# A change to a kernel

A Trainium2 kernel in raw Bass. Each change is traced through the code before it is run; then its result is given, and at the end why.

## The inputs

From the reference program:

~~~python
D_MODEL = 1024
BATCH = 1
SEQ = 128
DEPTH = 4
DEC_BATCH = 1
DEC_SEQ = 256
PAST_LEN = 128
GRID_W = 64
N_MIXERS = 4
N_LAYERS_POOL = (DEPTH + 3) // 4
N_LAYERS_SSD = (DEPTH + 2) // 4
N_LAYERS_CONV = (DEPTH + 1) // 4
N_LAYERS_ATTN = DEPTH // 4
N_MOD = 6
EPS = 1e-6
POOL_WINDOWS = (2, 4, 8, 16)
POOL_GROUP = D_MODEL // len(POOL_WINDOWS)
SSD_D_INNER = 2 * D_MODEL
SSD_HEAD_DIM = 64
SSD_HEADS = SSD_D_INNER // SSD_HEAD_DIM
SSD_GROUPS = 8
SSD_STATE = 128
SSD_CONV = 3
SSD_CHUNK = 128
SSD_GN = SSD_GROUPS * SSD_STATE
SSD_CONV_DIM = SSD_D_INNER + 2 * SSD_GN
SSD_IN_DIM = SSD_D_INNER + SSD_CONV_DIM + 2 * SSD_HEADS
CONF_KERNEL = 31
ATTN_HEADS = 8
ATTN_KV_HEADS = 2
ATTN_HEAD_DIM = 128
ROPE_THETA = 10000.0
Q_BLOCK = 128
FFN_DIM = 2816
FFN_CONV = 3
kernel_name = 'hybrid_diffusion_prefix_trunk_step'
~~~

The reference program's inputs, by name, type and shape:

~~~text
x_prompt: float32 [1, 128, 1024]
x_sample: float32 [1, 256, 1024]
state_ssd: float32 [1, 1, 2, 32, 64, 128]
cache_k: float32 [1, 1, 128, 2, 128]
cache_v: float32 [1, 1, 128, 2, 128]
c: float32 [1, 1024]
c_ctx: float32 [1024]
w_mod: float32 [4, 1024, 6144]
b_mod: float32 [4, 6144]
norm_g: float32 [4, 4, 1024]
pool_w: float32 [1, 4, 256, 256]
pool_scale: float32 [1, 1024]
ssd_w_in: float32 [1, 1024, 6208]
ssd_conv_w: float32 [1, 3, 4096]
ssd_conv_b: float32 [1, 4096]
ssd_dt_bias: float32 [1, 2, 32]
ssd_a_log: float32 [1, 2, 32]
ssd_d: float32 [1, 2, 32]
ssd_norm_g: float32 [1, 2048]
ssd_w_out: float32 [1, 2048, 1024]
conf_w_in: float32 [1, 1024, 2048]
conf_b_in: float32 [1, 2048]
conf_dw: float32 [1, 31, 1024]
conf_dw_b: float32 [1, 1024]
conf_ln_g: float32 [1, 1024]
conf_ln_b: float32 [1, 1024]
conf_w_out: float32 [1, 1024, 1024]
conf_b_out: float32 [1, 1024]
attn_w_qkv: float32 [1, 1024, 1536]
attn_q_g: float32 [1, 128]
attn_k_g: float32 [1, 128]
attn_w_o: float32 [1, 1024, 1024]
ffn_w_in: float32 [4, 1024, 5632]
ffn_dw: float32 [4, 3, 5632]
ffn_dw_b: float32 [4, 5632]
ffn_w_out: float32 [4, 2816, 1024]
~~~

## The kernel

This version passes the check below. Parts that the changes do not touch are left out, as marked.

~~~python
from contextlib import ExitStack
import numpy as np
import concourse.bass as bass
from concourse import mybir
F32 = mybir.dt.float32
F32R = mybir.dt.float32r
BF16 = mybir.dt.bfloat16
ALU = mybir.AluOpType
ACT = mybir.ActivationFunctionType
AX = mybir.AxisListType
P = 128
D = 1024
KD = D // P
CTX, LAT = 128, 256
LAT0 = CTX + 1
COLS = CTX + 1 + LAT + 1
AT = [0, LAT0, LAT0 + P]
# ... lines 18 to 20 left out
DEPTH = 4
# ... lines 22 to 27 left out
INNER = 2048
SSD_HEADS, HEAD = 32, 64
GROUPS, STATE = 8, 128
HPG = SSD_HEADS // GROUPS
GW = HPG * HEAD
KI = INNER // P
CONV_TILES = KI + 2 * GROUPS
# ... lines 35 to 40 stand in the diff
CGAP = REACH + CTX + REACH + 1 + LAT + REACH
# ... lines 42 to 49 left out
C_DWB, C_LNG, C_LNB, C_ALL = (C_BIN + k * KD for k in (2, 3, 4, 5))
AH, AKV, AD = 8, 2, 128
REP = AH // AKV
PAST = 128
# ... lines 54 to 58 left out
A_COS, A_SIN, A_PERM, A_G, A_V, A_ALL = 0, LAT, 2 * LAT, 2 * LAT + AD, 2 * LAT + AD + 2, 2 * LAT + AD + 2 + AKV * AD
SLOTS = 4
WIDE = 1024
# ... lines 62 to 74 left out
class Linear:
    def __init__(self, name, chunks, width=WIDE):
        self.name, self.chunks, self.width = name, chunks, width
def plan():
# ... lines 79 to 85 stand in the diff
        if l == 3:
            order += [Linear("qk", QK), Linear("v", 2), Linear("attn_out", KD)]
        order += [Linear(f"ffn_in{l}", FFN_TILES), Linear(f"ffn_out{l}", KF)]
# ... lines 89 to 91 left out
        s.n0, s.conv0 = n, conv
# ... lines 93 to 100 left out
def mod_plan():
    total = 6 * DEPTH
    phases = [list(range(START_VECTORS))]
    while phases[-1][-1] + 1 < total:
        first = phases[-1][-1] + 1
        phases.append(list(range(first, min(first + END_VECTORS, total))))
    slot, uses, before, last, count = [], [], [], {}, {}
# ... lines 108 to 116 left out
def build_trunk(nc, a, out):
    lin, order, owner, dve_at = plan()
    phases, mod_slot, mod_uses, mod_before = mod_plan()
    chunks = len(owner)
    with ExitStack() as ctx:
        def sb(name, shape, dt=F32, stack=ctx):
            return stack.enter_context(nc.sbuf_tensor(name, shape, dt))
        def sem(name):
            return ctx.enter_context(nc.semaphore(name))
        x = sb("x", [P, 3, D])
        h_hi = sb("h_hi", [P, KD, COLS], F32R)
        h_lo = sb("h_lo", [P, KD, COLS], F32R)
# ... lines 129 to 131 left out
        w_hi = sb("w_hi", [P, SLOTS, WIDE], F32R)
        w_lo = sb("w_lo", [P, SLOTS, WIDE], F32R)
        mod_raw = sb("mod_raw", [P, 2, 2 * D])
        gb = sb("gb", [P, 2, D])
        rowc = sb("rowc", [P, D])
        junk = sb("junk", [P, D], BF16)
        ident = sb("ident", [P, P])
        ones = sb("ones", [P, P])
        tri = sb("tri", [P, 2, P])
# ... lines 141 to 183 left out
        with ExitStack() as part:
            zt = sb("zt", [P, KI, COLS], F32, part)
            xbc = sb("xbc", [P, CONV_TILES, COLS], F32, part)
            state0 = sb("state0", [P, 2, 2, GW], F32, part)
# ... lines 188 to 194 stand in the diff
            y_lo = sb("y_lo", [P, KI, COLS], F32R, part)
# ... lines 196 to 206 left out
        with ExitStack() as part:
# ... lines 208 to 218 left out
            row_max = sb("row_max", [P, 2], F32, part)
# ... lines 220 to 225 stand in the diff
        flat_gb = gb[:, :, :].rearrange("p s n -> p (s n)")
        flat_wk = wk[:, :, :].rearrange("p s n -> p (s n)")
# ... lines 228 to 236 stand in the diff
        to_end = flat_stage[:, 512:704].rearrange("p (c h) -> p c h", c=3)
        full_decay = flat_stage[:, 704:896].rearrange("p (c h) -> p c h", c=3)
        state1 = by_dir(flat_stage[:, 896:1408])
        cb_mask = by_dir(flat_stage[:, 1408:1664])
        dt_columns = flat_stage[0:NDT, 1408:1408 + COLS]
# ... lines 242 to 246 left out
        pair = [ctx.enter_context(nc.psum_tensor(f"pair{i}", [P, 1024], F32)) for i in range(4)]
        def bank(i):
            return pair[i // 2][:, i % 2 * 512:(i % 2 + 1) * 512]
# ... lines 250 to 255 left out
        def tile_bank(j):
            return bank((j + 2) % 4)
# ... lines 258 to 267 left out
        w_used = sem("w_used")
        mod_loaded = [sem(f"mod_loaded{i}") for i in range(MOD_SLOTS)]
        mod_used = sem("mod_used")
# ... lines 271 to 284 left out
        weighed = sem("weighed")
# ... lines 286 to 292 left out
        h_lo_dve = sem("h_lo_dve")
# ... lines 294 to 299 left out
        conv_done = sem("conv_done")
# ... lines 301 to 304 left out
        evac = sem("evac")
# ... lines 306 to 308 left out
        dt_pe = sem("dt_pe")
        dt_act = sem("dt_act")
# ... lines 311 to 320 stand in the diff
        s_xend = sem("s_xend")
        s_cs = sem("s_cs")
        s_state = sem("s_state")
        s_taken = sem("s_taken")
        s_y = sem("s_y")
# ... lines 326 to 331 stand in the diff
        y_hi_ready = sem("y_hi_ready")
# ... lines 333 to 379 left out
        att_lo = sem("att_lo")
# ... lines 381 to 387 stand in the diff
            return s.width if s.name.startswith("conf") else s.width // 2
        def event(t, c):
            return 3 * t + c
# ... lines 391 to 395 left out
        def wait_out(engine, t, c):
            if c < 2:
                engine.wait_ge(out_done, 2 * t + c + 1)
            else:
                engine.wait_ge(w_used, lin[OUT[t]].n0 + lin[OUT[t]].chunks)
        def steps():
            for g in range(GROUPS):
# ... lines 403 to 408 stand in the diff
            return [(0, 1), (0,), (1,)][c]
# ... lines 410 to 415 left out
        def end_pieces(t):
            return range(first_piece(t + 1), first_piece(t + 1) + MOD_PIECES * len(phases[t + 1])) if t < 7 else range(0)
# ... lines 418 to 435 left out
            def did(self, ins):
                ins.then_inc(self.sem, 1)
                self.n += 1
                return self.n
            def wait(self, n=None):
                self.engine.wait_ge(self.sem, self.n if n is None else n)
        @block.sync
        def _(sp):
# ... lines 444 to 450 left out
            def load_to(n):
                while done[0] < n:
                    m = done[0]
                    s = owner[m]
                    if m >= SLOTS:
                        sp.wait_ge(w_low_pool, m - SLOTS + 1)
                        sp.wait_ge(w_low_dve, dve_at[m - SLOTS])
                    sp.dma_start(raw[:, m % SLOTS, 0:s.width], a[s.name][m - s.n0]).then_inc(w_loaded[m % SLOTS], 16)
                    done[0] += 1
# ... lines 460 to 495 left out
            sp.wait_ge(rows_ready, 3)
# ... lines 497 to 515 stand in the diff
                sp.wait_ge(s_out, 3 * GROUPS)
            def g_read(i):
                return (MOD_BYTES * (i + 1) - 1) // (8 * COLS)
            for n, s in enumerate(order[1:], 1):
# ... lines 520 to 526 left out
                elif s.name.startswith("ffn_out"):
                    l = int(s.name[-1])
                    t = 2 * l + 1
                    for k in range(s.chunks):
                        load_to(s.n0 + k + 1)
                        if t < 7:
# ... lines 533 to 535 left out
                            for i in range(6):
                                if k == min(g_read(i) + 7, KF - 1):
                                    sp.wait_ge(w_used, s.n0 + g_read(i) + 1)
                                    load_ends(t, 2 + i)
# ... lines 540 to 548 stand in the diff
                    sp.wait_ge(w_used, s.n0 + 6)
                    load_ends(2, 2, 7)
                    load_to(s.n0 + 15)
                    sp.wait_ge(y_lo_ready, KI)
                    load_ends(2, 4, 5, 6)
                    load_to(s.n0 + s.chunks)
                    sp.wait_ge(w_used, s.n0 + 11)
                    load_ends(2, 3, 8)
                    load_to(order[n + 1].n0 + SLOTS)
                    load_ends(2, *range(MOD_SLOTS, 12))
                elif s.name == "conf_in":
# ... lines 560 to 595 left out
        def _(pool):
            done = [0]
            def low_to(n):
                while done[0] < min(n, chunks):
                    m = done[0]
                    w = low_split(owner[m])
                    pool.wait_ge(w_rounded, m + 1)
                    pool.tensor_tensor(w_lo[:, m % SLOTS, 0:w], raw[:, m % SLOTS, 0:w],
                                       w_hi[:, m % SLOTS, 0:w].bitcast(F32), ALU.subtract).then_inc(w_low_pool, 1)
                    done[0] += 1
# ... lines 606 to 626 left out
            for d in range(2):
                sign = -1 if d else 1
# ... lines 629 to 635 stand in the diff
                        pool.wait_ge(s_state, u)
                    for d in state_dirs(c):
                        h0 = d * SSD_HEADS + g * HPG
                        ins = pool.tensor_tensor(x_end[:, d, :].rearrange("p (h q) -> p h q", h=HPG), xt,
# ... lines 640 to 642 left out
                    if u >= SCAN_SLOTS:
                        pool.wait_ge(s_y, u - SCAN_SLOTS + 1)
                    for d in range(2):
                        h0 = d * SSD_HEADS + g * HPG
                        pool.tensor_tensor(x_dt[u % SCAN_SLOTS][:, d, :].rearrange("p (h q) -> p h q", h=HPG), xt,
# ... lines 648 to 655 stand in the diff
                                [P, HPG, P]), ALU.mult).then_inc(s_cs, 1)
# ... lines 657 to 664 stand in the diff
                        pool.tensor_tensor(ssd_sum, ssd_sq[:, 0, :], ssd_sq[:, 1, :], ALU.add).then_inc(y_sq_added, 1)
                    elif m:
                        pool.wait_ge(y_sq_added, m - 1)
                        pool.tensor_tensor(ssd_sum, ssd_sum, ssd_sq[:, m % 4, :], ALU.add).then_inc(y_sq_added, 1)
# ... lines 669 to 695 left out
            def rope_pool():
                n0 = lin["qk"].n0
                pool.wait_ge(attn_loaded, 32)
                for i, t in enumerate(QK_ORDER):
                    low_to(n0 + i + 5)
                    pool.wait_ge(qk_normed, i + 1)
                    to = q_turned[:, t, :] if t < AH else k_all[:, t - AH, PAST:]
                    pool.tensor_tensor(to, qkv[:, t, LAT0:LAT0 + LAT], attn_tab[:, A_COS:A_COS + LAT],
                                       ALU.mult).then_inc(qk_cos, 1)
            low_to(lin["pool"].n0 + 2)
# ... lines 706 to 717 stand in the diff
                    low_to(lin["conf_out"].n0 + KD)
# ... lines 719 to 727 left out
        def _(act):
            done = [0]
            def round_to(n):
                while done[0] < min(n, chunks):
                    m = done[0]
                    w = owner[m].width
                    act.wait_ge(w_loaded[m % SLOTS], 16 * (m // SLOTS + 1))
                    if m >= SLOTS:
                        act.wait_ge(w_used, m - SLOTS + 1)
                    act.activation(w_hi[:, m % SLOTS, 0:w], raw[:, m % SLOTS, 0:w], ACT.Copy).then_inc(w_rounded, 1)
                    done[0] += 1
# ... lines 739 to 806 left out
            def ffn_in(l):
                s = lin[f"ffn_in{l}"]
                p0 = l * PAIRS
                for j in range(FFN_TILES):
# ... lines 811 to 815 left out
                    act.activation(acc[:, j % 4, :], tile_bank(j)[:, 0:COLS], ACT.Identity, scale=taps[:, l, j, 1:2],
                                   bias=taps[:, l, j, 3:4]).then_inc(acc_ready, 1)
# ... lines 818 to 825 left out
            def ssd_conv():
                s = lin["ssd_conv"]
                for j in range(CONV_TILES):
                    act.wait_ge(w_used, s.n0 + j + 1)
                    act.activation(xbc[:, j, :], tile_bank(j)[:, 0:COLS], ACT.Identity, scale=ssd_taps[:, j, 1:2],
                                   bias=ssd_taps[:, j, 3:4]).then_inc(acc_ready, 1)
# ... lines 832 to 834 left out
                    if j:
                        act.wait_ge(conv_done, s.conv0 + j)
# ... lines 837 to 858 stand in the diff
                        act.wait_ge(s_state, u - 1)
# ... lines 860 to 897 stand in the diff
            def conf_mix():
                s = lin["conf_in"]
                act.wait_ge(conf_loaded, 16)
                act.activation(tap_hi[:, :], conf_tab[:, CONV_DVE * TAPS31:KD * TAPS31], ACT.Copy).then_inc(tap_hi_ready, 1)
# ... lines 902 to 1022 left out
            for k in range(KD):
                act.wait_ge(pooled, k + 1)
                act.activation(h_hi[:, k, :], bank(6 + k % 2)[:, 0:COLS], ACT.Copy).then_inc(pooled_hi, 1)
            transition(0, lin["ffn_in0"].n0)
# ... lines 1027 to 1038 stand in the diff
                    round_to(lin["conf_out"].n0 + KD)
# ... lines 1040 to 1062 left out
        def _(vec):
# ... lines 1064 to 1066 left out
            def low_to(n):
                while done[0] < min(n, chunks):
                    m = done[0]
                    s = owner[m]
                    w0, w1 = low_split(s), s.width
                    if w0 < w1:
                        vec.wait_ge(w_rounded, m + 1)
                        vec.tensor_tensor(w_lo[:, m % SLOTS, w0:w1], raw[:, m % SLOTS, w0:w1],
                                          w_hi[:, m % SLOTS, w0:w1].bitcast(F32), ALU.subtract).then_inc(w_low_dve, 1)
                    done[0] += 1
# ... lines 1077 to 1204 left out
            def ssd_conv():
                s = lin["ssd_conv"]
                for j in range(CONV_TILES):
# ... lines 1208 to 1210 left out
                    vec.scalar_tensor_tensor(out=xbc[:, j, 1:COLS], in0=b[:, 0:COLS - 1], scalar=ssd_taps[:, j, 0:1],
                                             in1=xbc[:, j, 1:COLS], op0=ALU.mult, op1=ALU.add).then_inc(tap_first, 1)
                    vec.wait_ge(tap_first, c + 1)
# ... lines 1214 to 1220 stand in the diff
                    n[0] += 1
                    ins.then_inc(z_dt, 1)
                    vec.wait_ge(z_dt, n[0])
                r, v, mag, e, q = (rowc[:, j * 192:(j + 1) * 192] for j in range(5))
                v3 = v.rearrange("p (c h) -> p c h", c=3)
                vec.wait_ge(dt_pe, 1)
                link(vec.tensor_tensor(v3, bank(6)[:, 0:192].rearrange("p (c h) -> p c h", c=3),
                                       dt_rows[:, 0, :].unsqueeze(1).broadcast_to([P, 3, NDT]), ALU.add))
                link(vec.tensor_scalar(mag, v, -1.0, None, ALU.mult))
                link(vec.tensor_tensor(mag, mag, v, ALU.max))
                vec.wait_ge(dt_act, 2)
                link(vec.tensor_scalar(r, e, 2.0, None, ALU.add))
                link(vec.reciprocal(r, r))
                link(vec.tensor_tensor(r, r, e, ALU.mult))
                link(vec.tensor_tensor(mag, r, r, ALU.mult))
                link(vec.tensor_scalar(q, mag, 1.0 / 15, None, ALU.mult))
                for k in (13, 11, 9, 7, 5, 3):
                    link(vec.scalar_tensor_tensor(out=q, in0=q, scalar=1.0 / k, in1=mag, op0=ALU.add, op1=ALU.mult))
                link(vec.scalar_tensor_tensor(out=q, in0=q, scalar=1.0, in1=r, op0=ALU.add, op1=ALU.mult))
                link(vec.tensor_scalar(v, v, 0.0, None, ALU.max))
                flat_dt = dtv[:, :, :].rearrange("p c h -> p (c h)")
                link(vec.scalar_tensor_tensor(out=flat_dt, in0=q, scalar=2.0, in1=v, op0=ALU.mult, op1=ALU.add))
# ... lines 1243 to 1254 stand in the diff
                link(vec.tensor_tensor(to_end, to_end, dtv[:, :, :], ALU.mult))
                assert n[0] == DT_DVE
            def scan_dve():
# ... lines 1258 to 1260 left out
                def output(g, c, u):
                    vec.wait_ge(s_y, u + 1)
                    c0 = AT[c]
                    for t in range(2):
                        k = 2 * g + t
                        ins = vec.scalar_tensor_tensor(
# ... lines 1267 to 1272 left out
                def take_state(g, c, u):
# ... lines 1274 to 1285 left out
                    n = ch.did(vec.tensor_tensor(
                        state1[:, d, :].rearrange("p (h q) -> p h q", h=HPG),
                        state0[:, g % 2, d, :].rearrange("p (h q) -> p h q", h=HPG),
                        full_decay[:, c, h0:h0 + HPG].unsqueeze(2).broadcast_to([P, HPG, HEAD]), ALU.mult))
# ... lines 1290 to 1295 stand in the diff
                    vec.wait_ge(s_copied, u + 1)
                    if u:
# ... lines 1298 to 1325 stand in the diff
            def ssd_end():
                n0 = lin["ssd_out"].n0
                vec.wait_ge(s_out, 3 * GROUPS)
                vec.wait_ge(s_y, 3 * GROUPS)
                def y_low(m):
                    vec.wait_ge(y_hi_ready, m + 1)
                    vec.scalar_tensor_tensor(out=y_lo[:, m, :], in0=xbc[:, m, :], scalar=ssd_cols[:, 2, m:m + 1],
# ... lines 1333 to 1343 stand in the diff
            def conf_mix():
# ... lines 1345 to 1368 left out
                for m in range(KD + 2):
                    if m < KD:
                        vec.tensor_tensor(convolved[:, m, :], convolved[:, m, :], ln_inv, ALU.mult).then_inc(ln_scaled, 1)
                    if m >= 2:
                        t = m - 2
                        vec.wait_ge(mid_hi, t + 1)
                        for c0, w, k in STREAMS:
                            ins = vec.tensor_tensor(h_lo[:, t, c0:c0 + w],
# ... lines 1377 to 1469 left out
            for l in range(DEPTH):
                if l == 1:
# ... lines 1472 to 1480 stand in the diff
                    low_to(lin["conf_out"].n0 + KD)
# ... lines 1482 to 1496 left out
        def _(ten):
            def chunk_ready(n):
                ten.wait_ge(w_low_pool, n + 1)
                ten.wait_ge(w_low_dve, dve_at[n])
            def mod_piece(p):
# ... lines 1502 to 1507 left out
                for k in range(2):
                    for q in range(4):
                        ins = ten.matmul(to[32 * q:32 * q + 32, :], cond32[:, 2 * j + k, :], w[:, k, :, q, :],
                                         start=j == 0 and k == 0, stop=j == MOD_PIECES - 1 and k == 1,
                                         skip_group_check=True)
# ... lines 1513 to 1521 left out
            def turn_unit(t, c):
# ... lines 1523 to 1527 left out
                for k in range(KD):
# ... lines 1529 to 1540 stand in the diff
                ten.wait_ge(h_lo_dve, event(t, c) + 1)
            def fill(t, first, last):
                ten.wait_ge(weighed, event(t, 0) + 1)
# ... lines 1544 to 1557 left out
            def out_part(hi, lo, k, n, c, first, last):
                cols = slice(AT[c], AT[c] + P)
# ... lines 1560 to 1602 left out
            def ffn_out(l):
                s = lin[f"ffn_in{l}"]
                def free(c):
                    if c < 2:
                        ten.wait_ge(conv_done, s.conv0 + FFN_TILES - 2 * c)
# ... lines 1608 to 1626 stand in the diff
                        ten.wait_ge(s_out, u - 1)
                    ten.wait_ge(s_w, 2 * u + 2)
                    ten.wait_ge(s_xdt, 2 * u + 2)
                    if c:
                        ten.wait_ge(s_cs, 2 * v + 2)
                        ten.wait_ge(s_taken, 3 * g + 3)
                        ten.wait_ge(state_loaded[g % 2], 16 * (g // 2 + 1))
                    b = bank(4 + u % 2)
                    for h in range(HPG):
                        o = b[HEAD * (h % 2):HEAD * (h % 2 + 1), h // 2 * P:(h // 2 + 1) * P]
                        hs, ws = slice(h * HEAD, (h + 1) * HEAD), slice(h * P, (h + 1) * P)
                        terms = [(x_dt[u % SCAN_SLOTS][:, d, hs], decay[u % SCAN_SLOTS][:, d, ws]) for d in range(2)]
                        if c:
                            for d in range(2):
                                st = state0[:, g % 2, d, hs] if d == c - 1 else state1[:, d, hs]
                                terms.append((st, c_scaled[v % 2][:, d, ws]))
                        for n, (lhs, rhs) in enumerate(terms):
                            ins = ten.matmul(o, lhs, rhs, start=n == 0, stop=n == len(terms) - 1)
                    ins.then_inc(s_y, 1)
# ... lines 1646 to 1656 left out
                for g, c, u, v in steps():
# ... lines 1658 to 1661 left out
                    cols = slice(c0, c0 + P)
                    ten.transpose(b[:, 0:P], xbc[:, KI + g, cols], ident[:, :])
                    for t in range(2):
# ... lines 1665 to 1703 stand in the diff
                def ready(k):
                    ten.wait_ge(y_lo_ready, k + 1)
                    if k == KI - TAIL:
                        ten.wait_ge(y_sq_added, KI - 1)
                        for c in range(3):
                            ins = ten.matmul(bank(6)[:, c:c + 1], ssd_sum[:, AT[c]:AT[c] + P], ones[:, 0:1], start=True,
                                             stop=True, skip_group_check=True)
                        ins.then_inc(y_sum, 1)
# ... lines 1712 to 1718 stand in the diff
                in_start(3)
# ... lines 1720 to 1723 left out
                for t in range(CONV_PE):
# ... lines 1725 to 1728 left out
                    for k in range(TAPS31):
                        ten.wait_ge(diag_ready, t * TAPS31 + k + 1)
                        first, last = k == 0, k == TAPS31 - 1
# ... lines 1732 to 1992 left out
    state = np.ascontiguousarray(np.asarray(r["out_state"]).transpose(1, 2, 0)).reshape(1, 1, 2, SSD_HEADS, HEAD, STATE)
# ... lines 1994 to 1996 left out
~~~

## The check

Each version is built for the chip and then run in the instruction-level simulator with its race detector on. The run must end, and the outputs must be finite and agree with the reference within bounds. A version can fail by a data race, a semaphore race, a deadlock, NaN or inf, wrong values, a read of memory that it has not written, or a refusal by the build. The simulator fills memory that was never written with NaN and refuses most reads of bytes that still belong to an earlier tile.

## Change 1, to the kernel above

~~~diff
--- before.py
+++ after.py
@@ -35,6 +35,9 @@
 NDT = 2 * SSD_HEADS
 SCAN_LAG = 2
 SCAN_SLOTS = SCAN_LAG + 1
+SEG_SLOTS = 4
+Z_FIRST = 6
+Z_STEPS = 22
 DT_DVE = 20
 TAPS31 = 31
 REACH = TAPS31 // 2
@@ -79,7 +82,7 @@
     order = [Linear("pool", 2)]
     for l in range(DEPTH):
         if l == 1:
-            order += [Linear("ssd_conv", CONV_TILES), Linear("ssd_z", KI), Linear("ssd_dt", 1, KD * NDT),
+            order += [Linear("ssd_conv", CONV_TILES), Linear("ssd_dt", 1, KD * NDT), Linear("ssd_z", KI),
                       Linear("ssd_out", KI)]
         if l == 2:
             order += [Linear("conf_in", 2 * KD), Linear("conf_out", KD)]
@@ -188,7 +191,6 @@
             dtv = sb("dtv", [P, 3, NDT], F32, part)
             adt = sb("adt", [P, 3, NDT], F32, part)
             neg_cum = sb("neg_cum", [P, 3, NDT], F32, part)
-            back_cum = sb("back_cum", [P, 3, SSD_HEADS], F32, part)
         with ExitStack() as part:
             y_hi = sb("y_hi", [P, KI, COLS], F32R, part)
             sb("y_between", [P, KI, COLS], F32, part)
@@ -220,6 +222,7 @@
             neg_max = sb("neg_max", [P, 2], F32, part)
             row_sum = sb("row_sum", [P, 2], F32, part)
             inv_sum = sb("inv_sum", [P, 2], F32, part)
+        cum_dram = nc.dram_tensor("cum_dram", [2, 3, 2, GROUPS, HPG, P], F32, kind="Internal").ap()
         rows_dram = nc.dram_tensor("rows_dram", [2 + 2 * DEPTH, 16 * P], F32, kind="Internal").ap()
         g_hi, g_lo = g[:, :, 0, :], g[:, :, 1, :]
         flat_mod = mod_raw[:, :, :].rearrange("p s n -> p (s n)")
@@ -228,9 +231,10 @@
         flat_stage = stage[:, :, :, :].rearrange("p s k n -> p (s k n)")
         def by_dir(ap):
             return ap.rearrange("p (d n) -> p d n", d=2)
-        decay = [by_dir(flat_mod[:, k * 1024:(k + 1) * 1024]) for k in range(SCAN_SLOTS)]
-        c_scaled = [by_dir(flat_mod[:, 3072:4096]), by_dir(flat_gb[:, 1024:2048])]
-        turned = flat_gb[:, 0:1024].rearrange("p (u n) -> p u n", u=2)
+        decay = [by_dir(flat_mod[:, k * 1024:(k + 1) * 1024]) for k in range(SEG_SLOTS)]
+        c_scaled = [by_dir(flat_gb[:, k * 1024:(k + 1) * 1024]) for k in range(2)]
+        turned = rowc[:, :].rearrange("p (u n) -> p u n", u=2)
+        cum_rows = flat_wk[0:NDT, 0:2 * 3 * P].rearrange("p (k c n) -> p k c n", k=2, c=3)
         x_dt = [by_dir(flat_wk[:, k * 512:(k + 1) * 512]) for k in range(SCAN_SLOTS)]
         x_end = by_dir(flat_wk[:, 1536:2048])
         state_new = by_dir(flat_stage[:, 0:512])
@@ -311,10 +315,12 @@
         xbc_ready = sem("xbc_ready")
         s_turned = sem("s_turned")
         s_copied = sem("s_copied")
-        s_cum = sem("s_cum")
-        s_cexp = sem("s_cexp")
         s_seg = sem("s_seg")
-        s_seg_back = sem("s_seg_back")
+        s_least = sem("s_least")
+        cum_ready = sem("cum_ready")
+        cum_stored = sem("cum_stored")
+        seg_loaded = [sem(f"seg_loaded{i}") for i in range(SEG_SLOTS)]
+        rise_loaded = [sem(f"rise_loaded{i}") for i in range(2)]
         s_exp = sem("s_exp")
         s_w = sem("s_w")
         s_xdt = sem("s_xdt")
@@ -326,6 +332,7 @@
         s_out = sem("s_out")
         state_loaded = [sem(f"state_loaded{i}") for i in range(2)]
         state_stored = sem("state_stored")
+        z_silu = sem("z_silu")
         yz_ready = sem("yz_ready")
         y_sq_ready = sem("y_sq_ready")
         y_sq_added = sem("y_sq_added")
@@ -381,7 +388,7 @@
         block = ctx.enter_context(nc.Block())
         CONSTS = 6
         LOADS0 = 16 * 9
-        EVAC_Z, EVAC_DT = 0, KI
+        EVAC_DT, EVAC_Z = 0, 1
         EVAC_CONF = KI + 1
         EVAC_QK = EVAC_CONF + 2 * KD
         def low_split(s):
@@ -403,6 +410,10 @@
                 for c in range(3):
                     yield g, c, 3 * g + c, 2 * g + c - 1
         ALL_STEPS = list(steps())
+        def z_made(u):
+            return divmod(Z_FIRST * KD + min((KI - Z_FIRST) * KD, (KI - Z_FIRST) * KD * (u + 1) // Z_STEPS), KD)
+        def z_bank(m):
+            return bank((2, 3, 7)[m % 3])
         def latent_step(v):
             return 3 * (v // 2) + 1 + v % 2
         def state_dirs(c):
@@ -497,19 +508,32 @@
             load_ends(0, *range(START_SLOTS, MOD_SLOTS))
             load_to(lin["ffn_in0"].n0 + SLOTS)
             load_ends(0, *range(MOD_SLOTS, 12))
+            def heads_rows(kind, c, g):
+                return cum_dram[kind, c, :, g, :, :].rearrange("d h n -> d (h n)").unsqueeze(0).broadcast_to([P, 2, HPG * P])
             def scan_traffic():
-                for g in range(GROUPS):
-                    if g >= 2:
-                        sp.wait_ge(s_y, 3 * (g - 2) + 3)
-                        sp.wait_ge(s_taken, 3 * (g - 2) + 3)
+                z0 = lin["ssd_z"].n0
+                load_to(z0 + SLOTS + Z_FIRST)
+                sp.wait_ge(weighed, event(1, 2) + 1)
+                sp.wait_ge(mod_used, end_pieces(1)[-1] + 1)
+                sp.wait_ge(cum_stored, 32)
+                for g, c, u, v in steps():
+                    if u >= SEG_SLOTS:
+                        sp.wait_ge(s_y, u - SEG_SLOTS + 1)
+                    sp.dma_start(decay[u % SEG_SLOTS], heads_rows(0, c, g)).then_inc(seg_loaded[u % SEG_SLOTS], 16)
+                    if c:
+                        if v >= 2:
+                            sp.wait_ge(s_y, latent_step(v - 2) + 1)
+                        sp.dma_start(c_scaled[v % 2], heads_rows(1, c, g)).then_inc(rise_loaded[v % 2], 16)
                     else:
-                        sp.wait_ge(h_lo_dve, event(1, 2) + 1)
-                        sp.wait_ge(mod_used, end_pieces(1)[-1] + 1)
-                    sp.dma_start(state0[:, g % 2, :, :], a["state_in"][:, :, g * GW:(g + 1) * GW]
-                                 ).then_inc(state_loaded[g % 2], 16)
-                    if g >= 1:
-                        sp.wait_ge(s_taken, 3 * (g - 1) + 1)
-                        sp.dma_start(out["state"][:, :, (g - 1) * GW:g * GW], state_new).then_inc(state_stored, 16)
+                        if g >= 2:
+                            sp.wait_ge(s_y, 3 * (g - 2) + 3)
+                            sp.wait_ge(s_taken, 3 * (g - 2) + 3)
+                        sp.dma_start(state0[:, g % 2, :, :], a["state_in"][:, :, g * GW:(g + 1) * GW]
+                                     ).then_inc(state_loaded[g % 2], 16)
+                        if g:
+                            sp.wait_ge(s_taken, 3 * (g - 1) + 1)
+                            sp.dma_start(out["state"][:, :, (g - 1) * GW:g * GW], state_new).then_inc(state_stored, 16)
+                    load_to(z0 + z_made(u)[0] + SLOTS)
                 sp.wait_ge(s_taken, 3 * (GROUPS - 1) + 1)
                 sp.dma_start(out["state"][:, :, (GROUPS - 1) * GW:], state_new).then_inc(state_stored, 16)
                 sp.wait_ge(state_stored, 16 * GROUPS)
@@ -540,9 +564,10 @@
                     if t < 7:
                         load_to(order[n + 1].n0 + SLOTS)
                         load_ends(t, *range(MOD_SLOTS, 12))
+                elif s.name == "ssd_z":
+                    scan_traffic()
                 elif s.name == "ssd_out":
                     load_to(s.n0 + SLOTS)
-                    scan_traffic()
                     load_gate(2)
                     load_ends(2, 0, 1)
                     load_to(s.n0 + 13)
@@ -629,7 +654,10 @@
                 pool.affine_select(out=tri[:, d, :], in_=tri[:, d, :], compare_op=ALU.is_ge, fill=0.0, base=0,
                                    pattern=[[sign, P]], channel_multiplier=-sign).then_inc(consts, 1)
             def scan_pool():
+                z0 = lin["ssd_z"].n0
+                pool.wait_ge(cum_stored, 32)
                 for g, c, u, v in steps():
+                    low_to(z0 + z_made(u - 1)[0] + SLOTS)
                     pool.wait_ge(s_copied, u + 1)
                     xt = turned[:, u % 2, P:P + GW].rearrange("p (h q) -> p h q", h=HPG)
                     if u:
@@ -648,8 +676,8 @@
                                            dtv[:, c, h0:h0 + HPG].unsqueeze(2).broadcast_to([P, HPG, HEAD]),
                                            ALU.mult).then_inc(s_xdt, 1)
                     if c:
+                        pool.wait_ge(rise_loaded[v % 2], 16 * (v // 2 + 1))
                         for d in range(2):
-                            pool.wait_ge(s_cexp, 2 * v + d + 1)
                             cs = c_scaled[v % 2][:, d, :].rearrange("p (h i) -> p h i", h=HPG)
                             c0 = AT[c]
                             pool.tensor_tensor(cs, cs, xbc[:, KI + GROUPS + g, c0:c0 + P].unsqueeze(1).broadcast_to(
@@ -657,8 +685,7 @@
             def ssd_end():
                 n0 = lin["ssd_out"].n0
                 for m in range(KI):
-                    if m + 3 < KI:
-                        low_to(n0 + m + 3)
+                    low_to(n0 + min(m + SLOTS, KI))
                     pool.wait_ge(y_sq_ready, m + 1)
                     if m == 1:
                         pool.wait_ge(state_stored, 16 * GROUPS)
@@ -706,12 +733,10 @@
             transition(0, lin["ffn_in0"].n0)
             for l in range(DEPTH):
                 if l == 1:
-                    low_to(lin["ssd_dt"].n0 + 1)
+                    low_to(lin["ssd_z"].n0 + Z_FIRST)
                     pool.wait_ge(z_dt, DT_DVE)
                     scan_pool()
-                    low_to(lin["ssd_out"].n0 + 3)
                     ssd_end()
-                    low_to(lin["ssd_out"].n0 + KI)
                     transition(2, lin["ffn_in1"].n0)
                 if l == 2:
                     conf_pool()
@@ -837,22 +862,45 @@
                         act.activation(xbc[:, j - 1, :], xbc[:, j - 1, :], ACT.Silu).then_inc(xbc_ready, 1)
                 act.wait_ge(conv_done, s.conv0 + CONV_TILES)
                 act.activation(xbc[:, CONV_TILES - 1, :], xbc[:, CONV_TILES - 1, :], ACT.Silu).then_inc(xbc_ready, 1)
-            def ssd_z_dt():
+            def z_evac(m):
                 s = lin["ssd_z"]
-                for m in range(KI):
-                    act.wait_ge(w_used, s.n0 + m + 1)
-                    act.activation(zt[:, m, :], tile_bank(m)[:, 0:COLS], ACT.Silu).then_inc(evac, 1)
-                    round_to(s.n0 + m + 5)
+                act.wait_ge(w_used, s.n0 + m + 1)
+                act.activation(zt[:, m, :], z_bank(m)[:, 0:COLS], ACT.Copy).then_inc(evac, 1)
+                round_to(s.n0 + m + 5)
+            def dt_prepare():
                 act.wait_ge(w_used, lin["ssd_dt"].n0 + 1)
-                act.activation(dt_columns, tile_bank(KI)[0:NDT, 0:COLS], ACT.Copy).then_inc(evac, 1)
-            def dt_prepare():
+                act.activation(dt_columns, bank(7)[0:NDT, 0:COLS], ACT.Copy).then_inc(evac, 1)
+                round_to(lin["ssd_dt"].n0 + 5)
                 act.activation(rowc[:, 960:1024], dt_rows[:, 1, :], ACT.Exp).then_inc(dt_act, 1)
+                z_evac(0)
                 act.wait_ge(z_dt, 3)
                 act.activation(rowc[:, 576:768], rowc[:, 384:576], ACT.Exp, scale=-1.0).then_inc(dt_act, 1)
+                for m in range(1, 4):
+                    z_evac(m)
+                act.wait_ge(dt_pe, 2)
+                rows = bank(4)[0:NDT, 0:3 * P].rearrange("p (c n) -> p c n", c=3)
+                act.activation(cum_rows[:, 0, :, :], rows, ACT.Copy).then_inc(cum_ready, 1)
+                act.activation(cum_rows[:, 1, :, :], rows, ACT.Exp).then_inc(cum_ready, 1)
+                for k in range(2):
+                    act.wait_ge(cum_ready, k + 1)
+                    act.dma_start(cum_dram[k, :, :, :, :, :].rearrange("c d g h n -> (d g h) c n"),
+                                  cum_rows[:, k, :, :]).then_inc(cum_stored, 16)
                 act.wait_ge(z_dt, DT_DVE - 1)
                 act.activation(to_end, to_end, ACT.Exp).then_inc(dt_act, 1)
                 act.activation(full_decay, full_decay, ACT.Exp).then_inc(dt_act, 1)
+                for m in range(4, Z_FIRST):
+                    z_evac(m)
             def scan_act():
+                evacuated = Z_FIRST
+                def segments(g, c, u):
+                    act.wait_ge(seg_loaded[u % SEG_SLOTS], 16 * (u // SEG_SLOTS + 1))
+                    for d in range(2):
+                        for h in range(HPG):
+                            w = decay[u % SEG_SLOTS][:, d, h * P:(h + 1) * P]
+                            col = d * SSD_HEADS + g * HPG + h
+                            ins = act.activation(w, w, ACT.Identity, bias=neg_cum[:, c, col:col + 1])
+                    ins.then_inc(s_seg, 1)
+                segments(0, 0, 0)
                 for g, c, u, v in steps():
                     act.wait_ge(s_turned, u + 1)
                     if u >= 2:
@@ -860,38 +908,27 @@
                         act.wait_ge(s_xdt, 2 * (u - 1))
                         act.wait_ge(s_w, 2 * (u - 2) + 2)
                     act.activation(turned[:, u % 2, :], bank(u % 2), ACT.Copy).then_inc(s_copied, 1)
-                    if c:
-                        if v >= 2:
-                            act.wait_ge(s_y, latent_step(v - 2) + 1)
-                        for d in range(2):
-                            act.wait_ge(s_cum, 2 * u + d + 1)
-                            act.activation(c_scaled[v % 2][:, d, :], bank(2 + d), ACT.Exp).then_inc(s_cexp, 1)
-                    if u >= SCAN_SLOTS:
-                        act.wait_ge(s_y, u - SCAN_SLOTS + 1)
-                    act.wait_ge(s_cum, 2 * u + 2)
-                    for h in range(HPG):
-                        hs = slice(h * P, (h + 1) * P)
-                        ins = act.activation(decay[u % SCAN_SLOTS][:, 1, hs], bank(3)[:, hs], ACT.Relu, scale=-1.0,
-                                             bias=back_cum[:, c, g * HPG + h:g * HPG + h + 1])
-                    ins.then_inc(s_seg_back, 1)
-                    for d in range(2):
-                        if d:
-                            act.wait_ge(s_seg_back, u + 1)
-                        else:
-                            act.wait_ge(s_seg, u + 1)
-                        w = decay[u % SCAN_SLOTS][:, d, :]
-                        act.activation(w, w, ACT.Exp, scale=-1.0 if d else 1.0).then_inc(s_exp, 1)
+                    act.wait_ge(s_least, u + 1)
+                    w = decay[u % SEG_SLOTS][:, 0, :]
+                    act.activation(w, w, ACT.Exp).then_inc(s_exp, 1)
+                    if u + 1 < len(ALL_STEPS):
+                        segments(*ALL_STEPS[u + 1][:3])
+                    while evacuated < z_made(u)[0]:
+                        z_evac(evacuated)
+                        evacuated += 1
             def ssd_end():
                 n0 = lin["ssd_out"].n0
+                act.activation(zt[:, 0, :], zt[:, 0, :], ACT.Silu).then_inc(z_silu, 1)
                 for m in range(KI):
+                    if m + 1 < KI:
+                        act.activation(zt[:, m + 1, :], zt[:, m + 1, :], ACT.Silu).then_inc(z_silu, 1)
                     act.wait_ge(yz_ready, m + 1)
                     if m >= 4:
                         act.wait_ge(y_sq_added, m - 4 if m > 4 else 1)
                     act.activation(ssd_sq[:, m % 4, :], xbc[:, m, :], ACT.Square).then_inc(y_sq_ready, 1)
                     act.activation(y_hi[:, m, :], xbc[:, m, :], ACT.Identity, scale=ssd_cols[:, 2, m:m + 1]
                                    ).then_inc(y_hi_ready, 1)
-                    if m + 3 < KI:
-                        round_to(n0 + m + 3)
+                    round_to(n0 + min(m + SLOTS, KI))
                 act.wait_ge(y_sum, 1)
                 act.activation(ssd_std[:, :], bank(6)[:, 0:3], ACT.Sqrt, scale=1.0 / INNER,
                                bias=eps_col[:, 0:1]).then_inc(ssd_std_ready, 1)
@@ -1027,12 +1064,9 @@
             for l in range(DEPTH):
                 if l == 1:
                     ssd_conv()
-                    ssd_z_dt()
                     dt_prepare()
                     scan_act()
-                    round_to(lin["ssd_out"].n0 + 3)
                     ssd_end()
-                    round_to(lin["ssd_out"].n0 + KI)
                     transition(2, lin["ffn_in1"].n0)
                 if l == 2:
                     conf_mix()
@@ -1214,7 +1248,7 @@
                     vec.scalar_tensor_tensor(out=xbc[:, j, 0:COLS - 1], in0=b[:, 1:COLS], scalar=ssd_taps[:, j, 2:3],
                                              in1=xbc[:, j, 0:COLS - 1], op0=ALU.mult, op1=ALU.add).then_inc(conv_done, 1)
                     low_to(s.n0 + j + 5)
-                low_to(lin["ssd_dt"].n0 + 1)
+                low_to(lin["ssd_z"].n0 + 4)
             def dt_prepare():
                 n = [0]
                 def link(ins):
@@ -1243,12 +1277,12 @@
                 link(vec.scalar_tensor_tensor(out=adt[:, :, :], in0=rowc[:, 960:1024].unsqueeze(1).broadcast_to([P, 3, NDT]),
                                               scalar=-1.0, in1=dtv[:, :, :], op0=ALU.mult, op1=ALU.mult))
                 assert n[0] == DT_DVE - 2
+                low_to(lin["ssd_z"].n0 + Z_FIRST)
                 vec.wait_ge(dt_pe, 2)
-                cum = bank(7)[:, 0:192].rearrange("p (c h) -> p c h", c=3)
-                total = bank(7)[:, 192:384].rearrange("p (c h) -> p c h", c=3)
+                cum = bank(5)[:, 0:192].rearrange("p (c h) -> p c h", c=3)
+                total = bank(5)[:, 192:384].rearrange("p (c h) -> p c h", c=3)
                 ch.did(vec.tensor_scalar(neg_cum[:, :, :], cum, -1.0, None, ALU.mult))
                 ch.did(vec.tensor_copy(full_decay, total))
-                ch.did(vec.tensor_copy(back_cum[:, :, :], cum[:, :, SSD_HEADS:]))
                 ch.wait()
                 link(vec.tensor_tensor(to_end, full_decay, neg_cum[:, :, :], ALU.add))
                 vec.wait_ge(dt_act, 4)
@@ -1290,6 +1324,12 @@
                     ch.wait(n)
                     vec.tensor_tensor(state1[:, d, :], state1[:, d, :], bank(6)[:, d * GW:(d + 1) * GW],
                                       ALU.add).then_inc(s_taken, 1)
+                def least(u):
+                    vec.wait_ge(s_seg, u + 1)
+                    w = decay[u % SEG_SLOTS]
+                    vec.tensor_tensor(w[:, 0, :], w[:, 0, :], w[:, 1, :], ALU.min).then_inc(s_least, 1)
+                z0 = lin["ssd_z"].n0
+                least(0)
                 for g, c, u, v in steps():
                     if u:
                         take_state(*ALL_STEPS[u - 1][:3])
@@ -1298,28 +1338,19 @@
                         vec.wait_ge(s_w, 2 * u)
                     for d in range(2):
                         ch.did(vec.tensor_tensor(cb_mask[:, d, :], turned[:, u % 2, P + GW:], tri[:, d, :], ALU.mult))
-                    masks = ch.n
-                    if u >= SCAN_SLOTS:
-                        vec.wait_ge(s_y, u - SCAN_SLOTS + 1)
-                    vec.wait_ge(s_cum, 2 * u + 1)
-                    if c:
-                        vec.wait_ge(s_cexp, 2 * v + 1)
-                    for h in range(HPG):
-                        col = g * HPG + h
-                        ins = vec.tensor_scalar(decay[u % SCAN_SLOTS][:, 0, h * P:(h + 1) * P], bank(2)[:, h * P:(h + 1) * P],
-                                                neg_cum[:, c, col:col + 1], 0.0, ALU.add, ALU.min)
-                        if h == HPG - 1:
-                            ins.then_inc(s_seg, 1)
-                        else:
-                            ch.did(ins)
-                    ch.wait(masks)
-                    for d in range(2):
-                        vec.wait_ge(s_exp, 2 * u + d + 1)
-                        w = decay[u % SCAN_SLOTS][:, d, :].rearrange("p (h i) -> p h i", h=HPG)
-                        vec.tensor_tensor(w, w, cb_mask[:, d, :].unsqueeze(1).broadcast_to([P, HPG, P]),
-                                          ALU.mult).then_inc(s_w, 1)
+                    ch.wait()
+                    vec.wait_ge(s_exp, u + 1)
+                    w = decay[u % SEG_SLOTS].rearrange("p d (h i) -> p d h i", h=HPG)
+                    for d in (1, 0):
+                        if d == 0:
+                            vec.wait_ge(s_w, 2 * u + 1)
+                        vec.tensor_tensor(w[:, d, :, :], w[:, 0, :, :], cb_mask[:, d, :].unsqueeze(1).broadcast_to(
+                            [P, HPG, P]), ALU.mult).then_inc(s_w, 1)
+                    if u + 1 < len(ALL_STEPS):
+                        least(u + 1)
                     if u >= SCAN_LAG:
                         output(*ALL_STEPS[u - SCAN_LAG][:3])
+                    low_to(z0 + z_made(u)[0] + SLOTS)
                 take_state(*ALL_STEPS[-1][:3])
                 for step in ALL_STEPS[-SCAN_LAG:]:
                     output(*step[:3])
@@ -1333,11 +1364,11 @@
                                              in1=y_hi[:, m, :].bitcast(F32), op0=ALU.mult, op1=ALU.subtract
                                              ).then_inc(y_lo_ready, 1)
                 for m in range(KI):
+                    vec.wait_ge(z_silu, m + 1)
                     vec.tensor_tensor(xbc[:, m, :], xbc[:, m, :], zt[:, m, :], ALU.mult).then_inc(yz_ready, 1)
                     if m:
                         y_low(m - 1)
-                    if m + 3 < KI:
-                        low_to(n0 + m + 3)
+                    low_to(n0 + min(m + SLOTS, KI))
                 y_low(KI - 1)
                 vec.wait_ge(ssd_std_ready, 1)
                 vec.reciprocal(ssd_inv[:, :], ssd_std[:, :]).then_inc(ssd_inv_ready, 1)
@@ -1472,9 +1503,7 @@
                     ssd_conv()
                     dt_prepare()
                     scan_dve()
-                    low_to(lin["ssd_out"].n0 + 3)
                     ssd_end()
-                    low_to(lin["ssd_out"].n0 + KI)
                     transition(2, lin["ffn_in1"].n0)
                 if l == 2:
                     conf_mix()
@@ -1529,12 +1558,14 @@
                     ins = ten.transpose(pair[3][:, k * P:(k + 1) * P], wk[:, e % 2, k * P:(k + 1) * P], ident[:, :])
                     if k % 4 == 3:
                         ins.then_inc(unit_turned, 1)
+            def tile_part(to, n, w, cols, k):
+                wh, wl = (v[:, n % SLOTS, k * w:(k + 1) * w] for v in (w_hi, w_lo))
+                ten.matmul(to, wh, h_hi[:, k, cols], start=k == 0, stop=False, skip_group_check=True)
+                ten.matmul(to, wh, h_lo[:, k, cols], start=False, stop=False, skip_group_check=True)
+                return ten.matmul(to, wl, h_hi[:, k, cols], start=False, stop=k == KD - 1, skip_group_check=True)
             def tile(to, n, w, cols):
                 for k in range(KD):
-                    wh, wl = (v[:, n % SLOTS, k * w:(k + 1) * w] for v in (w_hi, w_lo))
-                    ten.matmul(to, wh, h_hi[:, k, cols], start=k == 0, stop=False, skip_group_check=True)
-                    ten.matmul(to, wh, h_lo[:, k, cols], start=False, stop=False, skip_group_check=True)
-                    ins = ten.matmul(to, wl, h_hi[:, k, cols], start=False, stop=k == KD - 1, skip_group_check=True)
+                    ins = tile_part(to, n, w, cols, k)
                 return ins
             def unit_there(t, c):
                 ten.wait_ge(h_lo_pool, event(t, c) + 1)
@@ -1608,19 +1639,43 @@
                 def ready(k):
                     ten.wait_ge(g_lo_ready, l * PAIRS + k + 1)
                 out_product(lin[f"ffn_out{l}"], 2 * l + 1, g_hi, g_lo, ready, free)
+            def z_part(m, k):
+                z = lin["ssd_z"]
+                if k == 0:
+                    if m < 2:
+                        ten.wait_ge(conv_done, lin["ssd_conv"].conv0 + CONV_TILES - 3 + m)
+                    else:
+                        ten.wait_ge(evac, EVAC_Z + m - 2 if m > 2 else EVAC_DT + 1)
+                    chunk_ready(z.n0 + m)
+                ins = tile_part(z_bank(m)[:, 0:COLS], z.n0 + m, P, slice(0, COLS), k)
+                if k == KD - 1:
+                    ins.then_inc(w_used, 1)
+            def z_tiles(first, last):
+                for m in range(first, last):
+                    for k in range(KD):
+                        z_part(m, k)
             def dt_prepare():
+                dt = lin["ssd_dt"]
+                chunk_ready(dt.n0)
+                tile(bank(7)[0:NDT, 0:COLS], dt.n0, NDT, slice(0, COLS)).then_inc(w_used, 1)
+                z_tiles(0, 1)
                 ten.wait_ge(evac, EVAC_DT + 1)
                 for c in range(3):
                     ins = ten.transpose(bank(6)[:, c * NDT:(c + 1) * NDT], dt_columns[:, AT[c]:AT[c] + P],
                                         ident[0:NDT, 0:NDT])
                 ins.then_inc(dt_pe, 1)
+                z_tiles(1, 4)
                 ten.wait_ge(z_dt, DT_DVE - 2)
-                cum = bank(7)[:, 0:192].rearrange("p (c h) -> p c h", c=3)
+                cum = bank(5)[:, 0:192].rearrange("p (c h) -> p c h", c=3)
                 for d in range(2):
                     hs = slice(d * SSD_HEADS, (d + 1) * SSD_HEADS)
+                    for c in range(3):
+                        ten.matmul(bank(4)[hs, c * P:(c + 1) * P], adt[:, c, hs], tri[:, d, :], start=True, stop=True,
+                                   skip_group_check=True)
                     ten.matmul(cum[:, :, hs], tri[:, d, :], adt[:, :, hs], start=True, stop=True, skip_group_check=True)
-                ten.matmul(bank(7)[:, 192:384], ones[:, :], adt[:, :, :].rearrange("p c h -> p (c h)"),
+                ten.matmul(bank(5)[:, 192:384], ones[:, :], adt[:, :, :].rearrange("p c h -> p (c h)"),
                            start=True, stop=True, skip_group_check=True).then_inc(dt_pe, 1)
+                z_tiles(4, Z_FIRST)
             def scan_pe():
                 def output(g, c, u, v):
                     if u >= 2:
@@ -1665,39 +1720,25 @@
                         ten.transpose(b[:, (t + 1) * P:(t + 2) * P], xbc[:, 2 * g + t, cols], ident[:, :])
                     ten.matmul(b[:, 3 * P:], xbc[:, KI + g, cols], xbc[:, KI + GROUPS + g, cols],
                                start=True, stop=True).then_inc(s_turned, 1)
+                    now, then = (KD * m + k for m, k in (z_made(u - 1), z_made(u)))
+                    for i in range(now, (now + then) // 2):
+                        z_part(*divmod(i, KD))
                     if u:
                         states((u - 1) % 3, u - 1)
-                    for d in range(2):
-                        if u:
-                            ten.wait_ge((s_seg, s_seg_back)[d], u)
-                        for h in range(HPG):
-                            col = d * SSD_HEADS + g * HPG + h
-                            ins = ten.matmul(bank(2 + d)[:, h * P:(h + 1) * P],
-                                             adt[:, c, col:col + 1].broadcast_to([P, P]), tri[:, d, :],
-                                             start=True, stop=True, skip_group_check=True)
-                        ins.then_inc(s_cum, 1)
+                    for i in range((now + then) // 2, then):
+                        z_part(*divmod(i, KD))
                     if u >= SCAN_LAG:
                         output(*ALL_STEPS[u - SCAN_LAG])
                 states(2, 3 * GROUPS - 1)
                 for step in ALL_STEPS[-SCAN_LAG:]:
                     output(*step)
             def ssd():
-                conv, z, dt = lin["ssd_conv"], lin["ssd_z"], lin["ssd_dt"]
+                conv = lin["ssd_conv"]
                 in_start(1)
                 for j in range(CONV_TILES):
                     if j >= 4:
                         ten.wait_ge(conv_done, conv.conv0 + j - 3)
                     in_tile(conv, j, 1)
-                for m in range(KI):
-                    if m < 4:
-                        ten.wait_ge(conv_done, conv.conv0 + CONV_TILES - 3 + m)
-                    else:
-                        ten.wait_ge(evac, EVAC_Z + m - 3)
-                    chunk_ready(z.n0 + m)
-                    tile(tile_bank(m)[:, 0:COLS], z.n0 + m, P, slice(0, COLS)).then_inc(w_used, 1)
-                chunk_ready(dt.n0)
-                ten.wait_ge(evac, EVAC_Z + KI - 3)
-                tile(tile_bank(KI)[0:NDT, 0:COLS], dt.n0, NDT, slice(0, COLS)).then_inc(w_used, 1)
                 dt_prepare()
                 scan_pe()
                 sums = lin["ssd_out"]
@@ -1712,7 +1753,7 @@
                 def free(c):
                     ten.wait_ge(s_out, 3 * GROUPS)
                     ten.wait_ge(s_taken, 3 * GROUPS)
-                    ten.wait_ge(s_exp, 6 * GROUPS)
+                    ten.wait_ge(evac, EVAC_Z + KI)
                 out_product(sums, 2, y_hi, y_lo, ready, free)
             def conf():
                 s = lin["conf_in"]
~~~

### Trace

1. Hunks in the diff's order.
- Constants: `SEG_SLOTS = 4`, `Z_FIRST = 6`, `Z_STEPS = 22`.
- `plan`: `ssd_dt` moves before `ssd_z`.
- Buffers: `back_cum` goes and DRAM `cum_dram` comes. `decay` has four slots in `flat_mod`, `c_scaled` sits in `flat_gb`, `turned` in `rowc`, `cum_rows` in `flat_wk`.
- Semaphores: `s_cum`, `s_cexp`, `s_seg_back` go; `s_least`, `cum_ready`, `cum_stored`, `seg_loaded`, `rise_loaded`, `z_silu` come.
- `EVAC_DT, EVAC_Z = 0, 1`; `z_made`, `z_bank` (banks 2, 3, 7).
- SP: `scan_traffic` loads decay and rise rows, and moves to the `ssd_z` branch.
- Pool, ACT, DVE: z weights are handled inside the scan; in `ssd_end`, rounding and low parts go to `n0 + min(m + SLOTS, KI)`, and the later separate calls go.
- PE: z tiles in parts; cumulative sums in banks 4 and 5; `free` waits on `evac`.

2. Sizes. `decay` slot 3 ends at 4096 and `mod_raw` holds 2 * 2048 = 4096. `c_scaled` ends at 2048 = 2 * D. `turned` needs 2 * 512 = 1024, which is `rowc`. `cum_rows` takes 768 columns of `wk` on 64 partitions. All fit.

3. Does `turned` overwrite live `rowc`? ACT enters the scan after `act.wait_ge(z_dt, DT_DVE - 1)`, and the last reader of `rowc`, the `adt` link, is number DT_DVE - 2. Closed. `cum_rows` shares columns with `x_dt`; Pool starts with `pool.wait_ge(cum_stored, 32)`, the full count of both stores, so the DMA reads have ended. The Trainium skill says only the full count means all data has landed, and 32 is that count here.

4. Is `cum_dram` written before its read? ACT waits on `cum_ready` before each store, and SP waits for `cum_stored` 32 before `heads_rows`. The row index (d g h) is d*32 + g*4 + h, which matches `bank(4)[hs, ...]`. Closed.

5. Is one exponent right for both directions? `adt` is never positive. For i >= j the forward difference is <= 0 and the backward one >= 0, so `min` takes the forward one; for i <= j the reverse. The masks then select. The loop `(1, 0)` writes direction 1 from `w[:, 0]` first, waits for `s_w` 2u+1, then overwrites direction 0. Values hold.

6. PSUM banks. The last conv tiles 28 and 29 sit in banks 2 and 3. z tile 0 waits for `conv_done` at +29, tile 1 at +30: both free. Tile 2 uses bank 7 after `evac` 1 (dt). Tile m > 2 waits for `evac` m - 1, which is z tile m - 3, the previous user of that bank. Scan outputs reuse banks 4 and 5 only after chains through `cum_stored` and `s_w`. No conflict.

7. Scan loops. `z_made`: u=0 gives (6,3), u=4 gives (8,2), u=21 gives (16,0), and it stays there. At u=0, Pool's `low_to(z0 + 10)` needs chunk z9 rounded; ACT's `z_evac(5)` does `round_to(z0 + 10)`, and SP's opening `load_to(z0 + 4 + 6)` loads z9. At u=4, decay slot 0 is reloaded after `s_y` 1, set by PE in its step 2, while ACT wants it at the end of step 3. A rise reload at v=2 waits for `s_y` 2, set in PE step 3, before Pool step 4 needs it. At u=21 everybody reaches z0 + 20, that is out chunks 0 to 3, loaded by `load_to(z0 + 16 + 4)`. No cycle in the scan.

8. `ssd_end`, with n0 = `ssd_out`.n0, KI = 16. ACT in trip m now does `round_to(n0 + min(m + SLOTS, KI))`:
- m=0: up to n0+4, already done.
- m=1: chunk n0+4, needs `w_used` n0+1, i.e. PE's k=0. That needs y_lo 0, which DVE makes in trip 1 from `y_hi_ready` 1. It proceeds.
- m=11: chunk n0+14.
- m=12: `min(16, 16)`, so chunk n0+15.
Before the change the guard `m + 3 < KI` made trip 12 stop at n0+15, so chunk n0+14 was the last in the loop. Chunk n0+15 was rounded only by the removed `round_to(lin["ssd_out"].n0 + KI)` after the whole of `ssd_end`.

9. Who loads chunk n0+15, and when? The SP `ssd_out` branch keeps these lines: `load_to(s.n0 + 15)`, then `sp.wait_ge(y_lo_ready, KI)`, then `load_ends(2, 4, 5, 6)`, then `load_to(s.n0 + s.chunks)`. `load_to(n)` stops at `done[0] == n`, so the first loads chunks up to n0+14. Chunk n0+15 is issued only after `y_lo_ready` reaches 16.

10. Can `y_lo_ready` reach 16 while ACT is in trip 12? `y_low(m)` begins with `vec.wait_ge(y_hi_ready, m + 1)`. `y_hi` 13, 14 and 15 come from ACT trips 13, 14 and 15. In trip 12 ACT has issued `y_hi` 12 (count 13) and then, inside `round_to`, executes `act.wait_ge(w_loaded[m % SLOTS], 16 * (m // SLOTS + 1))` for the last chunk. That count belongs to the DMA SP has not issued. So ACT waits for SP, SP for `y_lo_ready` 16, and DVE for `y_hi` from ACT. DVE itself also stops in trip 12, since its `low_to(n0 + 16)` waits for `w_rounded` of the same chunk.

11. Could something else load that chunk earlier? The in-scan calls cap at z0 + 20 = n0 + 4. The bodies of `load_gate` and `load_ends` are left out; the printed calls name mod slots, and explicit weight loads stand beside them. No printed line loads chunk n0+15 before the wait. The cycle does not depend on timing.

12. Remaining places. `z_silu` counts m+1 before each `yz` product, with Silu m+1 issued one trip ahead: fine. `free` waits for `evac` 17 = 1 + 16, reached at the last z evacuation. PE's `y_sq_added` wait depends on `TAIL`, whose line is left out; the cycle above exists without it.

13. Weighing. The scan rework closes on all printed counts. The fault is that the loops in `ssd_end` now go up to `KI`, the sixteenth chunk included, while SP still holds the sixteenth chunk behind `y_lo_ready` 16. It is met on every schedule, after the scan, and no data race was found before it. The forecast is that the run stops with ACT, DVE, Pool and SP waiting on one another.

Verdict before the run: it deadlocks (chance of passing: 5 in 100).

### Result

The version failed with a data race.

~~~text
RaceCondition: Single-core race (core 0)
READ(mod_raw) without proper synchronization with prior op WRITE(mod_raw) which is DVE instruction #480, but this READ is only synchronized with DVE instructions through #476.
Prior Instruction I-7297 : DVE TensorTensor wait:S[s_w]>=9 out=[dt.float32@mod_raw_set:[[4096, 128], [1, 512]]] in=[dt.float32@mod_raw_set:[[4096, 128], [1, 512]], dt.float32@stage_set+1408:[[2048, 128], [0, 4], [1, 128]]] op=AluOpType.mult  update:S[s_w]++1
Current Instruction I-13841 :  PE Matmult wait:S[s_xdt]>=8 out=[dt.float32@pair2_set+512:[[1024, 64], [1, 128]]] in=[dt.float32@mod_raw_set:[[4096, 128], [1, 128]], dt.float32@wk_set:[[2048, 128], [1, 64]]] start_tensor_calc=True stop_tensor_calc=False tile_size=(128, 64) tile_position=(0, 0) 
~~~

## Trying a fix

The write with `s_w` >= 9 is DVE's second mask product of step 4, into `decay[4 % SEG_SLOTS]`, slot 0. The PE read with `s_xdt` >= 8 belongs to output step 3. Its factors belong in slot 3, but `output` kept `decay[u % SCAN_SLOTS]`, so 3 % 3 picks slot 0. Its `s_w` wait, 8, does not cover step 4's write, and the values would be wrong too. `decay` growing to `SEG_SLOTS` with this reader left behind set it off. The reader must use the writers' modulus; `x_dt` still has three slots. A later fault, steps 8 to 10 of the trace, also holds: the cap `KI` makes trip 12 demand chunk 15 before SP can issue it. The loops need cap `KI - 1`, the last chunk following `ssd_end`.

~~~diff
--- before.py
+++ after.py
@@ -686,5 +686,5 @@
                 n0 = lin["ssd_out"].n0
                 for m in range(KI):
-                    low_to(n0 + min(m + SLOTS, KI))
+                    low_to(n0 + min(m + SLOTS, KI - 1))
                     pool.wait_ge(y_sq_ready, m + 1)
                     if m == 1:
@@ -738,4 +738,5 @@
                     scan_pool()
                     ssd_end()
+                    low_to(lin["ssd_out"].n0 + KI)
                     transition(2, lin["ffn_in1"].n0)
                 if l == 2:
@@ -929,5 +930,5 @@
                     act.activation(y_hi[:, m, :], xbc[:, m, :], ACT.Identity, scale=ssd_cols[:, 2, m:m + 1]
                                    ).then_inc(y_hi_ready, 1)
-                    round_to(n0 + min(m + SLOTS, KI))
+                    round_to(n0 + min(m + SLOTS, KI - 1))
                 act.wait_ge(y_sum, 1)
                 act.activation(ssd_std[:, :], bank(6)[:, 0:3], ACT.Sqrt, scale=1.0 / INNER,
@@ -1068,4 +1069,5 @@
                     scan_act()
                     ssd_end()
+                    round_to(lin["ssd_out"].n0 + KI)
                     transition(2, lin["ffn_in1"].n0)
                 if l == 2:
@@ -1369,5 +1371,5 @@
                     if m:
                         y_low(m - 1)
-                    low_to(n0 + min(m + SLOTS, KI))
+                    low_to(n0 + min(m + SLOTS, KI - 1))
                 y_low(KI - 1)
                 vec.wait_ge(ssd_std_ready, 1)
@@ -1505,4 +1507,5 @@
                     scan_dve()
                     ssd_end()
+                    low_to(lin["ssd_out"].n0 + KI)
                     transition(2, lin["ffn_in1"].n0)
                 if l == 2:
@@ -1691,5 +1694,5 @@
                         o = b[HEAD * (h % 2):HEAD * (h % 2 + 1), h // 2 * P:(h // 2 + 1) * P]
                         hs, ws = slice(h * HEAD, (h + 1) * HEAD), slice(h * P, (h + 1) * P)
-                        terms = [(x_dt[u % SCAN_SLOTS][:, d, hs], decay[u % SCAN_SLOTS][:, d, ws]) for d in range(2)]
+                        terms = [(x_dt[u % SCAN_SLOTS][:, d, hs], decay[u % SEG_SLOTS][:, d, ws]) for d in range(2)]
                         if c:
                             for d in range(2):
~~~

PE now reads the slot that SP, ACT and DVE fill for its step, and SP's reload wait on `s_y` covers that read. Inside `ssd_end` nothing asks beyond chunk 14, which needs `w_used` only for PE's k = 10, as before the change; chunk 15 follows the loops, when `y_lo_ready` can reach 16. No space is added. The left-out lines around `load_gate`, `ssd_sq` and the scan's PSUM waits could still hide a fault of the moved buffers. Chance of passing: 77 in 100.

The patched version passed the check.

The run confirms the whole patch in the simulator; it was not run on a chip. PE's new index cures the race. No run tested the `KI - 1` cap or the three restored calls alone. They give up preparing the sixteenth chunk inside `ssd_end`. "The loops need cap `KI - 1`" is too strong: issuing SP's `load_to(s.n0 + s.chunks)` before its `y_lo_ready` wait would break that cycle too.

## Why change 1 failed

The deciding rule comes from the code: writer and reader of a ring need the same modulus, or a semaphore count for one step guards another step's slot. Before the change every user of `decay` took it modulo `SCAN_SLOTS`, which protected PE's line. A chip would be harmed (not run): under any timing PE multiplies step 3's `x_dt` by another step's slot.

The trace in hindsight. Step 7 went wrong. It tested reuse with "decay slot 0 is reloaded after `s_y` 1" and assumed that PE's read for step u uses slot u % 4. Step 1 noted four slots, but no step listed the readers of `decay`, and no hunk of the change touches the index in PE's `output`.

Step 13's "The scan rework closes on all printed counts" is therefore false. Its ranking also fails, because the scan comes before `ssd_end`.

The deadlock of steps 8 to 11 follows from the printed lines, provided that the left-out bodies of `load_gate` and `load_ends` load no weight chunk. The race was reported first, so no run shows that deadlock. The patched version does not have it, since its loops in `ssd_end` stop short of the last chunk, which follows them.

One detail of step 7 is also false: not everybody reaches z0 + 20 at u = 21. Pool calls `low_to` with `z_made(u - 1)`, which gives z0 + 19 there, and it reaches z0 + 20 at u = 22, which does no harm.

To carry over. When a change gives a ring buffer a new slot count, list every index into it on every engine, including readers in lines that the diff leaves alone, and evaluate each at the first step where the old and new moduli differ.
